# A change to a kernel

A Trainium2 kernel in Tile. Each change is traced through the code before it is run; then its result is given, and at the end why.

## The inputs

From the reference program:

~~~python
D_MODEL = 1024
BATCH = 1
SEQ = 512
DEPTH = 1
SSM_GROUP = 16
SSM_WIDTH = D_MODEL // 2
SSM_GROUPS = SSM_WIDTH // SSM_GROUP
SSM_STATE = 64
CONV_WIDTH = D_MODEL
CONV_K = 3
D_FF = 4 * D_MODEL
NORM_EPS = 1e-6
DT_MIN = 1e-3
DT_MAX = 1e-1
SPLIT_SIZES = (SSM_WIDTH, CONV_WIDTH, CONV_WIDTH, CONV_WIDTH, D_MODEL, D_MODEL)
IN_COLS = sum(SPLIT_SIZES)
SPLIT_POINTS = tuple(int(v) for v in np.cumsum(SPLIT_SIZES)[:-1])
CTX_LEN = 256
GRID_W = 64
MIX_W = D_MODEL
F_W = MIX_W // 2
F_GROUPS = 4
F_GROUP_W = F_W // F_GROUPS
DN_W = MIX_W - F_W
DN_HEADS = 4
DK = DN_W // DN_HEADS
DV = DN_W // DN_HEADS
QK_W = DN_HEADS * DK
V_W = DN_HEADS * DV
CONV_CH = 2 * QK_W + V_W
W_IN = F_W + CONV_CH + V_W + 4 * DN_HEADS
CHUNK = 64
N_GROUPS = 4
EXPERTS_PER_GROUP = 8
N_EXPERTS = N_GROUPS * EXPERTS_PER_GROUP
TOP_K = 2
D_EXPERT = D_MODEL // 2
MOE_BLOCK = 128
EPS = 1e-6
_drawn_inputs = setup_inputs
def setup_inputs(seed=0):
    out = dict(first_inputs(seed))
    for name, value in second_inputs(seed + 1).items():
        if name != "x":
            out[name + "_2"] = value
    return out
def setup_inputs(seed=0):
    import zlib
    import numpy as np
    out = dict(_drawn_inputs(seed))
    spreads = {}
    factors = {'lam_re': 64.0,
     'lam_im': 30.208,
     'log_dt': 28.752,
     'ssm_b_re': 39.779,
     'ssm_b_im': 31.544,
     'ssm_c_re': 38.712,
     'ssm_c_im': 40.552,
     'conv_b': 4.546,
     'norm_mlp_g': 2.725,
     'ctx_2': 5.347,
     'c_ctx_2': 8.0,
     'b_mod_2': 4.131,
     'norm1_g_2': 7.313,
     'onorm_g_2': 8.0,
     'norm2_g_2': 4.418,
     'b_group_2': 8.0,
     'b_router_2': 25.938,
     'final_g_2': 8.456}
    for name, (base, spread) in spreads.items():
        noise = np.random.default_rng([zlib.crc32(name.encode()), seed]).standard_normal(out[name].shape)
        drawn = base * np.exp(spread * noise) if base else spread * noise
        out[name] = __import__('jax').numpy.asarray(drawn.astype(out[name].dtype))
    for name, factor in factors.items():
        out[name] = (out[name] * factor).astype(out[name].dtype)
    return out
~~~

## The kernel

This version passes the check below. Parts that the changes do not touch are left out, as marked.

~~~python
import math
import numpy as np
from contextlib import ExitStack
from functools import partial
import concourse.bass as bass
from concourse import mybir
F32 = mybir.dt.float32
F32R = mybir.dt.float32r
BF16 = mybir.dt.bfloat16
I32 = mybir.dt.int32
AF = mybir.ActivationFunctionType
ALU = mybir.AluOpType
PSUM = bass.MemoryType.PSUM
P = 128
D = 1024
T = 512
# ... lines 17 to 22 left out
INLINE = 2
# ... lines 24 to 27 left out
def consts_np():
    f32 = np.float32
    p = np.arange(P)
    q = p % 64
    j64 = np.arange(64)
    j32 = np.arange(32)
    parts = {}
    parts["ident"] = np.eye(P)
    same = (p[:, None] // 64) == (p[None, :] // 64)
    parts["triF"] = same & (p[:, None] <= p[None, :])
    parts["triB"] = same & (p[:, None] >= p[None, :])
    parts["same"] = same
    parts["triS"] = p[:, None] < p[None, :]
    parts["mS0"] = j64[None, :] < q[:, None]
    parts["mS1"] = j64[None, :] > q[:, None]
    parts["mI0"] = j64[None, :] >= q[:, None]
    parts["mI1"] = j64[None, :] <= q[:, None]
    odd = (p // 32) % 2
    parts["qm"] = np.stack([odd - 1.0, -1.0 * odd, 1.0 - odd, odd], 1)
    parts["pm"] = np.stack([(p // 16) % 2 == 0, (p // 16) % 2 == 1], 1)
# ... lines 48 to 54 stand in the diff
        cols += v.shape[1]
    out["c_pack"] = np.concatenate([v.astype(f32) for v in parts.values()], 1)
    def cs(num, den):
        a = 2 * np.pi * ((num % den).astype(np.float64)) / den
        return np.cos(a).astype(f32), np.sin(a).astype(f32)
    c, s = cs(p[:, None] * p[None, :], P)
    out["c_dft1"] = np.concatenate([c, s], 1)
    t = np.arange(256)
    d2 = np.zeros((P, 2, 2, 2, 256), f32)
# ... lines 64 to 71 left out
class Kern:
    def __init__(self, tc, es, ins):
# ... lines 74 to 76 left out
        self.chunk = 0
# ... lines 78 to 81 left out
    def pool(self, name, bufs=1, space=None, es=None, **kw):
        es = es or self.es
        if space is None:
            return es.enter_context(self.tc.tile_pool(name=name, bufs=bufs, **kw))
        return es.enter_context(self.tc.tile_pool(name=name, bufs=bufs, space=space, **kw))
# ... lines 87 to 97 left out
    def weights(self, w, r0, kt, c0, cols):
# ... lines 99 to 102 left out
        for c in range(0, cols, P):
            H = self.wp.tile([P, 8, P], F32R, tag="wh", bufs=2, name=self.nm("wh"))
            L = self.wp.tile([P, 8, P], F32R, tag="wl", bufs=2, name=self.nm("wl"))
            nc.scalar.copy(H[:, :kt], W[:, :kt, c:c + P])
            self.lsub.tensor_sub(L[:, :kt], W[:, :kt, c:c + P], f(H[:, :kt]))
            yield H, L
    def accH(self, ps, H, aH, aL, k, sl=slice(None)):
        self.nc.tensor.matmul(ps, H[:, k], aH[:, k, sl], start=(k == 0), stop=False)
        self.nc.tensor.matmul(ps, H[:, k], aL[:, k, sl], start=False, stop=False)
    def acc3(self, ps, H, L, aH, aL, kt, sl=slice(None), begun=False):
# ... lines 113 to 117 left out
    def dense(self, w, aH, aL, consume, c0, ncols, r0=0, kt=8, fill=0, begun=()):
        m = 0
        for c in range(c0, c0 + ncols, 256):
            for H, L, *b in begun[m:] or self.weights(w, r0, kt, c, 256):
                ps = b[0] if b else self.pp.tile([P, T], F32, tag="acc", bufs=3, name=self.nm("acc"))
# ... lines 123 to 126 left out
    def split(self, src, H, L):
        self.nc.scalar.copy(H, src)
        self.nc.vector.tensor_sub(L, src, f(H))
    def rsqrt(self, out, v, w, q, scale, eps):
        V = self.nc.vector
        V.tensor_scalar(w, v, scale * 64 / 9, eps * 64 / 9, op0=ALU.mult, op1=ALU.add)
        V.tensor_scalar(out.bitcast(I32), w.bitcast(I32), -0.5, 1597463007.0, op0=ALU.mult, op1=ALU.add)
# ... lines 134 to 136 left out
        V.scalar_tensor_tensor(out, q, 5.0, out, op0=ALU.add, op1=ALU.mult)
        V.tensor_mul(q, out, out)
        V.scalar_tensor_tensor(q, q, -4.5 / 64, w, op0=ALU.mult, op1=ALU.mult)
        V.scalar_tensor_tensor(out, q, 1.5, out, op0=ALU.add, op1=ALU.mult)
# ... lines 141 to 144 left out
    def spread(self, ps, r, nt):
        nc = self.nc
        pt = self.pp.tile([P, T], F32, tag="tp", bufs=1, name=self.nm("tp"))
        nc.tensor.transpose(pt[:nt, :P], r, self.ident)
        rt = self.cp.tile([4, P], F32, tag="rt", bufs=2, name=self.nm("rt"))
        nc.vector.tensor_copy(rt[:nt], pt[:nt, :P])
        for t in range(nt):
            nc.tensor.matmul(ps[:, t * P:(t + 1) * P], self.ident[:nt, t:t + 1].broadcast_to([nt, P]), rt[:nt],
# ... lines 153 to 155 left out
    def exp_small(self, pool, out, x, shape, tag):
# ... lines 157 to 160 left out
        ki = pool.tile(shape, I32, tag=tag + "i", name=self.nm("ei"))
# ... lines 162 to 179 left out
    def setup(self):
# ... lines 181 to 189 left out
        ni = COFF["ident"][1]
        assert COFF["ident"][0] == 0
        nc.gpsimd.dma_start(pk[:, :ni], ins["c_pack"][:, :ni])
        self.c = {k: pk[:, o:o + n] for k, (o, n) in COFF.items()}
        self.ident = self.c["ident"]
# ... lines 195 to 197 left out
    def vectors(self):
# ... lines 199 to 218 left out
        ni = COFF["ident"][1]
# ... lines 220 to 226 left out
        pt = self.pp.tile([P, T], F32, tag="tp", bufs=1, name=self.nm("tp"))
        nc.tensor.transpose(pt[:, :32], lr, self.ident[:32, :32])
        nc.vector.tensor_copy(self.lam, pt[:, :32])
        tes.close()
    def transpose(self, out, in_, eng=None):
        nc = self.nc
        pt = self.pp.tile([P, T], F32, tag="tp", bufs=1, name=self.nm("tp"))
        nc.tensor.transpose(pt[:, :P], in_, self.ident)
        (eng or nc.vector).tensor_copy(out, pt[:, :P])
# ... lines 236 to 240 left out
    def to_cols(self, xt, take):
        for k in range(KD):
            pt = self.pp.tile([P, T], F32, tag="acc", bufs=3, name=self.nm("acc"))
            for t in range(4):
                self.nc.tensor.transpose(pt[:, t * P:(t + 1) * P], xt[:, t, k * P:(k + 1) * P], self.ident)
# ... lines 246 to 264 left out
    def s5_prep(self, kp, sp):
# ... lines 266 to 272 left out
        for g2 in range(2):
            src = ins["log_dt"][0].rearrange("(j g) -> g j", g=2)[g2:g2 + 1, :]
            nc.sync.dma_start(ldt[64 * g2:64 * g2 + 64, :], src.to_broadcast([64, 16]))
        V = nc.vector
# ... lines 277 to 281 left out
        V.tensor_scalar(k, k, MAGIC, None, op0=ALU.subtract)
# ... lines 283 to 289 left out
        V.tensor_scalar(q, r, 0.25, None, op0=ALU.mult)
# ... lines 291 to 295 left out
        V.scalar_tensor_tensor(s4, s4, 1.0, q, op0=ALU.add, op1=ALU.mult)
# ... lines 297 to 301 left out
        V.tensor_scalar(c4, c4, 1.0, None, op0=ALU.add)
# ... lines 303 to 331 left out
        abB = ab.unsqueeze(1).broadcast_to(FS)
        V.tensor_tensor(fa, abB, f(ph).unsqueeze(2).broadcast_to(FS), op=ALU.mult)
        V.tensor_scalar(fb, fa, MAGIC, MAGIC, op0=ALU.add, op1=ALU.subtract)
        V.tensor_sub(fa, fa, fb)
        V.tensor_tensor(fb, abB, pl.unsqueeze(2).broadcast_to(FS), op=ALU.mult)
# ... lines 337 to 348 left out
        qrB, qiB = (a.unsqueeze(2).broadcast_to(BS) for a in (qr, qi))
# ... lines 350 to 373 left out
    def s5(self, sp, u, zH, zL):
        nc = self.nc
        V, G = nc.vector, nc.gpsimd
        S = [P, T]
        def t(tag, bufs=1):
            return sp.tile(S, F32, tag=tag, bufs=bufs, name=self.nm(tag))
        st = {}
        for j in range(16):
            fr = t("fr")
            n = t("m1")
            V.tensor_tensor(fr.rearrange("p (a b) -> p a b", b=16),
                            self.fa[:, j, :32].unsqueeze(2).broadcast_to([P, 32, 16]),
# ... lines 386 to 435 left out
    def block1(self):
        nc, ins = self.nc, self.ins
        V, A = nc.vector, nc.scalar
        B = [P, KD, T]
# ... lines 440 to 465 left out
        cH = ap_.tile(B, F32R, tag="D", name="cH")
        cL = ap_.tile(B, F32R, tag="E", name="cL")
        cw, cb = self.v["conv_w"], self.v["conv_b"]
# ... lines 469 to 507 left out
        lp = tp = self.pool("late", es=aes)
# ... lines 509 to 511 left out
            s = tp.tile([P, T], F32, tag="sg", bufs=2, name=self.nm("sg"))
# ... lines 513 to 520 left out
        mH = ap_.tile(B, F32R, tag="D", name="mH")
        mL = ap_.tile(B, F32R, tag="E", name="mL")
        def take_gs(m, ps):
            s = tp.tile([P, T], F32, tag="sg", bufs=2, name=self.nm("sg"))
# ... lines 525 to 528 left out
        self.dense(w_in, xH, xL, take_gs, 3584, D, fill=1)
# ... lines 530 to 533 left out
        self.hT = hT = hp.tile(B, F32, tag="hT", name="hT")
# ... lines 535 to 548 left out
                s = tp.tile([P, T], F32, tag="sg", bufs=2, name=self.nm("sg"))
# ... lines 550 to 564 left out
            fH = ap_.tile(B, F32R, tag="D", name=self.nm("fH"))
            fL = ap_.tile(B, F32R, tag="E", name=self.nm("fL"))
            def take_f(m, ps):
                r = tp.tile([P, T], F32, tag="sg", bufs=2, name=self.nm("sg"))
# ... lines 569 to 573 left out
                ps = self.pp.tile([P, T], F32, tag="acc", bufs=3, name=self.nm("acc"))
                nc.tensor.matmul(ps, self.ones, sq, start=True, stop=True)
                w = tp.tile([P, T], F32, tag="sg", bufs=2, name=self.nm("sg"))
# ... lines 577 to 579 left out
                s = tp.tile([P, T], F32, tag="sg", bufs=2, name=self.nm("sg"))
# ... lines 581 to 587 left out
                            s = tp.tile([P, T], F32, tag="sg", bufs=2, name=self.nm("sg"))
# ... lines 589 to 670 left out
    def gates(self, dp, aH, aL, nt, ps=None):
        nc = self.nc
        V, A = nc.vector, nc.scalar
# ... lines 674 to 676 left out
            ps = self.pp.tile([P, T], F32, tag="acc", bufs=3, name=self.nm("acc"))
# ... lines 678 to 680 left out
        pt = self.pp.tile([P, T], F32, tag="tp", bufs=1, name=self.nm("tp"))
# ... lines 682 to 684 left out
        def t_(n):
            return dp.tile(S, F32, tag=n, name=self.nm(n))
# ... lines 687 to 692 left out
        A.activation(e, e, AF.Ln, bias=1.0)
        V.scalar_tensor_tensor(g, gx, 0.0, e, op0=ALU.max, op1=ALU.add)
        V.tensor_tensor(g, g, self.ea.unsqueeze(1).broadcast_to(S), op=ALU.mult)
        V.tensor_scalar(g, g, -1.0, None, op0=ALU.mult)
        return beta, g
    def delta(self, dp, nt, kT, k_tok, v_tok, beta, g, qT, Sb, fresh, E, oT):
        nc = self.nc
        V, A, M = nc.vector, nc.scalar, nc.tensor
# ... lines 701 to 705 left out
        def t_(tag, shape, dt=F32, bufs=1):
            return dp.tile(shape, dt, tag=tag, bufs=bufs, name=self.nm(tag))
# ... lines 708 to 711 left out
        ps = q_("gc")
# ... lines 713 to 721 left out
        V.tensor_tensor(egl, gl_ps, gc, op=ALU.subtract)
# ... lines 723 to 726 left out
        pt = self.pp.tile([P, T], F32, tag="tp", bufs=1, name=self.nm("tp"))
# ... lines 728 to 752 left out
        A.activation(Zf, Zf, AF.Exp, scale=-1.0)
# ... lines 754 to 819 left out
        D = {0: x1[:, :HT], 1: x2[:, HT:NI]}
# ... lines 821 to 828 left out
        for step in range(2):
            res = [q_("cp") for _ in range(nb2)]
            for i in range(NI):
                d, a = divmod(i, HT)
                for par in range(2):
                    src = slice(64 * par + 32 * (1 - d), 64 * par + 32 * (1 - d) + 32)
# ... lines 835 to 857 left out
        for d in range(2):
            u4 = U[:, d].rearrange("p (h t) j -> p h t j", t=nt)
            def sc(a):
# ... lines 861 to 963 left out
        ps = self.pp.tile([P, T], F32, tag="tp", bufs=1, name=self.nm("tp"))
# ... lines 965 to 967 left out
        pt = self.pp.tile([P, T], F32, tag="q", bufs=4, name=self.nm("pt"))
# ... lines 969 to 972 left out
        pt = self.pp.tile([P, T], F32, tag="tp", bufs=1, name=self.nm("tp"))
# ... lines 974 to 978 left out
        pt = self.pp.tile([P, T], F32, tag="tp", bufs=1, name=self.nm("tp"))
# ... lines 980 to 984 left out
        V, A = nc.vector, nc.scalar
# ... lines 986 to 1026 left out
            ps = self.pp.tile([P, T], F32, tag="acc", bufs=3, name=self.nm("acc"))
# ... lines 1028 to 1052 left out
    def x_path(self):
        nc, ins = self.nc, self.ins
        V, A, M, Q = nc.vector, nc.scalar, nc.tensor, nc.gpsimd
        B = [P, KD, T]
        nt = 4
        hT, hp = self.hT, self.hp
# ... lines 1059 to 1068 left out
            return self.pp.tile([P, T], F32, tag="acc", bufs=3, name=self.nm("acc"))
# ... lines 1070 to 1073 left out
        ps = acc_()
# ... lines 1075 to 1083 left out
        r1, e_ = (self.cp.tile([P, 4], F32, name=n) for n in ("r1", "s1"))
# ... lines 1085 to 1087 left out
        first = [(*hl, acc_()) for hl in self.weights(w, 0, 8, 1024, 256)]
# ... lines 1089 to 1108 left out
        def conv(tile_i, ps, out):
# ... lines 1110 to 1118 left out
            for n in range(nt_):
                A.activation(dg[:, n], self.ident, AF.Copy, scale=cols[n])
# ... lines 1121 to 1123 left out
        def behind(i, end):
            last = []
            def take(m, ps):
                y = y_()
                conv(i + m, ps, y)
                if last:
                    end(*last.pop())
                last.append((m, y))
                if m == 3:
                    end(*last.pop())
            return take
        def end_k(m, y):
            A.activation(y, y, AF.Silu)
            self.unit(y, kT[:, m], k_tok, nt, m)
        sq_ = dp.tile([P, 16], F32, name="ssq")
        def end_q(m, y):
            A.activation(qT[:, m], y, AF.Silu)
# ... lines 1141 to 1144 left out
        def end_v(m, y):
            A.activation(y, y, AF.Silu)
            self.tok(y, v_tok, nt, m)
        beta, g = self.gates(dp, xH, xL, nt, gps)
        self.rsqrt(r1, e_, *self.small4()[1:], 1.0 / D, 1e-6)
        pb = self.pp.tile([P, T], F32, tag="q", bufs=4, name=self.nm("bc"))
        self.spread(pb, r1, nt)
        for k in range(KD):
            V.scalar_tensor_tensor(hT[:, k], hT[:, k], gF[:, k:k + 1], pb, op0=ALU.mult, op1=ALU.mult)
        nc.scalar.dma_start(x2d, hT)
        E = hp.tile([P, 8, T], F32, tag="hT", name="E")
        late, Sb = {}, [self.S0]
        def oT_():
            late["o"] = dp.tile([P, 4, T], F32, tag="qT", name="oT")
            Sb.append(dp.tile([P, 8, P], F32, tag="pad0", name="S1"))
# ... lines 1160 to 1166 left out
        def take_z(m, ps):
            A.activation(zd[:, m], ps, AF.Silu)
        takes = {"k": (1024, behind(4, end_k)), "q": (512, behind(0, end_q)), "z": (2048, take_z),
                 "v": (1536, behind(8, end_v))}
        for part in ORDER.split():
            if len(part) == 3:
                c0, take = takes[part[0]]
                m0 = int(part[1])
                self.dense(w, xH, xL, lambda m, ps: take(m0 + m, ps), c0 + P * m0, P * int(part[2]),
                           begun=first if part[:2] == "k0" else ())
# ... lines 1177 to 1188 left out
        self.dense(w, xH, xL, lambda m, ps: A.copy(fT[:, m], ps), 0, 512)
# ... lines 1190 to 1196 left out
        for m in range(4):
# ... lines 1198 to 1202 left out
            for b in range(2):
# ... lines 1204 to 1211 left out
                A.copy(FH[:, 2 * b:2 * b + 2], pv)
# ... lines 1213 to 1238 left out
        on = self.v["onorm_g_2"]
        r, w_, q_ = self.small4(16)
        for t in range(nt):
            sq = y_()
            A.activation(sq, o_tok[:, t], AF.Square)
            V.tensor_reduce(w_[:, 4 * t:4 * t + 4], sq.rearrange("p (h e) -> p h e", h=4), axis=mybir.AxisListType.X,
# ... lines 1245 to 1248 left out
        for t in range(nt):
            o4 = o_tok[:, t].rearrange("p (h e) -> p h e", h=4)
            V.tensor_tensor(o4, o4, r[:, 4 * t:4 * t + 4].unsqueeze(2).broadcast_to([P, 4, P]), op=ALU.mult)
        for h in range(4):
            pt = self.pp.tile([P, T], F32, tag="q", bufs=4, name=self.nm("ot"))
            for t in range(nt):
                M.transpose(pt[:, t * P:(t + 1) * P], o_tok[:, t, h * P:(h + 1) * P], self.ident)
# ... lines 1256 to 1266 left out
        self.acc = rp.tile([P, 4, D], F32, name="x3")
# ... lines 1268 to 1272 left out
        gd = self.dr.tile([2, D], F32, name="gd")
# ... lines 1274 to 1279 left out
        ps = self.pp.tile([P, T], F32, tag="tp", bufs=1, name=self.nm("tp"))
        for k in range(KD):
            M.matmul(ps[:, :36], mx[:, 24 + k:25 + k].broadcast_to([P, P]), self.wr[:, k], start=(k == 0), stop=(k == KD - 1))
        V.tensor_add(self.br, self.br, ps[:, :36])
        V.tensor_tensor(self.wr, self.wr, G2.unsqueeze(2).broadcast_to([P, 8, 36]), op=ALU.mult)
        lt_ps = self.pp.tile([P, T], F32, tag="q", bufs=4, name="lt")
        def take_2(m, ps):
# ... lines 1287 to 1296 left out
            if m % 4 == 3:
                for t in range(4):
                    ps = self.pp.tile([P, T], F32, tag="q", bufs=4, name=self.nm("x3"))
                    for k in range(4):
                        M.transpose(ps[:, k * P:(k + 1) * P], hs[m - 3 + k][:, t * P:(t + 1) * P], self.ident)
                    A.copy(self.acc[:, t, P * (m - 3):P * (m + 1)], ps)
        self.dense(ins["w_out_2"][0], mO, mOl, take_2, 0, D, r0=512, kt=4)
        ps = acc_()
# ... lines 1305 to 1310 left out
    def route(self, lt_ps, r2):
        nc, ins = self.nc, self.ins
        V, A, M = nc.vector, nc.scalar, nc.tensor
        rp = self.rp
        self.xmd = self.dr.tile([T + 1, D], F32, name="xmd")
        es = ExitStack()
        self.ew.append(self.pool("ewb", reuse_waits="tile"))
        self.lp = lp = self.pool("lists")
        self.rank = lp.tile([P, 4, 32], F32, name="rank")
        self.vals = vals = lp.tile([P, 4, 16, 6], F32R, name="vals")
        self.toks = lp.tile([P, 4, 2], F32R, name="toks")
        self.extra = lp.tile([1, 33], I32, name="extra")
        self.both = lp.tile([1, 16], I32, name="both")
# ... lines 1324 to 1328 left out
        for h in range(2):
            A.copy(lt[:, 256 * h:256 * h + 256], lt_ps[64 * h:64 * h + 36, :256])
        lg_ps = self.pp.tile([P, T], F32, tag="tp", bufs=1, name="lg")
        for t in range(4):
            M.transpose(lg_ps[:, 36 * t:36 * t + 36], lt[:, t * P:(t + 1) * P], self.ident[:36, :36])
        for t in range(4):
            A.activation(self.rows[t].rearrange("q (h k p) -> q h k p", h=2, k=4),
                         self.acc[:, t].rearrange("q (h p k) -> q h k p", h=2, k=4), AF.Copy, scale=r2[:, t:t + 1])
# ... lines 1337 to 1341 left out
        def t_(*shape, dt=F32):
            cnt[0] += 1
            return xp.tile([P, *shape], dt, name=f"rt{cnt[0]}")
        L = t_(4, 36)
        V.tensor_tensor(L, lg_ps[:, :144].rearrange("p (t c) -> p t c", c=36),
                        r2.unsqueeze(2).broadcast_to([P, 4, 36]), op=ALU.mult)
        V.tensor_tensor(L, L, self.br.unsqueeze(1).broadcast_to([P, 4, 36]), op=ALU.add)
        X = mybir.AxisListType.X
        iota = self.c["iota"]
        def bc(a, n):
            return a.unsqueeze(2).broadcast_to([P, 4, n])
        def first_max(a, n):
            m, q, pm, oh = t_(4), t_(4, n), t_(4), t_(4, n)
            V.tensor_reduce(m, a, axis=X, op=ALU.max)
            V.tensor_tensor(q, a, bc(m, n), op=ALU.is_equal)
            V.scalar_tensor_tensor(q, q, -100.0, iota[:, :n].unsqueeze(1).broadcast_to([P, 4, n]),
                                   op0=ALU.mult, op1=ALU.add)
            V.tensor_reduce(pm, q, axis=X, op=ALU.min)
            V.tensor_tensor(oh, q, bc(pm, n), op=ALU.is_equal)
            return m, oh
        def softmax(a, m, n):
# ... lines 1363 to 1365 left out
            V.tensor_reduce(s, e, axis=X, op=ALU.add)
# ... lines 1367 to 1369 left out
        def pick(e, oh, n):
            q, s = t_(4, n), t_(4)
            V.tensor_mul(q, e, oh)
            V.tensor_reduce(s, q, axis=X, op=ALU.add)
# ... lines 1374 to 1378 left out
        ogB = og.unsqueeze(3).broadcast_to(S4)
        V.tensor_tensor(el, L[:, :, 4:].rearrange("p t (g e) -> p t g e", g=4), ogB, op=ALU.mult)
        V.tensor_reduce(elg, el.rearrange("p t g e -> p t e g"), axis=X, op=ALU.add)
# ... lines 1382 to 1386 left out
        def spread(a, b):
            V.tensor_tensor(a.rearrange("p t (g e) -> p t g e", g=4), ogB, b.unsqueeze(2).broadcast_to(S4), op=ALU.mult)
        V.tensor_add(oh12, o1, o2)
        spread(mk, oh12)
        V.tensor_copy(self.toks, self.c["tok"].unsqueeze(2).broadcast_to([P, 4, 2]))
        V.tensor_copy(vals[:, :, :, 0], self.c["tok"].unsqueeze(2).broadcast_to([P, 4, 16]))
# ... lines 1393 to 1403 left out
        V.tensor_scalar(ov, ov, MAGIC, MAGIC, op0=ALU.add, op1=ALU.subtract)
        V.tensor_scalar(ov, ov, 0.0, None, op0=ALU.max)
        V.tensor_copy(self.extra[:, :32], ov)
        V.tensor_reduce(q, ov, axis=X, op=ALU.max)
# ... lines 1408 to 1420 left out
        V.tensor_tensor(w12, o1, bc(p1, 8), op=ALU.mult)
        V.tensor_tensor(e2, o2, bc(p2, 8), op=ALU.mult)
# ... lines 1423 to 1425 left out
        v4 = vals.rearrange("p t (b a) v -> p t a b v", a=2)
# ... lines 1427 to 1429 left out
        V.tensor_scalar(tk, self.c["tok"], -float(T), None, op0=ALU.add)
        V.tensor_tensor(d2, s4[:, :, :, 0], s4[:, :, :, 1], op=ALU.add)
        for a in range(2):
            V.scalar_tensor_tensor(v4[:, :, a, :, 1], d2[:, :, a], float(T), bc(tk, 8), op0=ALU.mult, op1=ALU.add)
# ... lines 1434 to 1439 left out
    def moe(self, out):
        nc, ins, tc = self.nc, self.ins, self.tc
        V, A, M = nc.vector, nc.scalar, nc.tensor
        X = mybir.AxisListType.X
        mp = self.pool("moe", reuse_waits="tile")
        pp = self.pool("mps", space=PSUM)
        acc = self.acc
        wg, wu, wd = (ins[f"w_{n}_2"][0] for n in ("gate", "up", "down"))
        iota = self.c["iota"]
        r1 = self.rp.tile([P, 4, 512], F32, tag="h3a", name="moe1")
# ... lines 1450 to 1456 stand in the diff
            return pp.tile([P, 512], F32, tag=tag, bufs=bufs, name=self.nm(tag))
        def expert(i):
            return i % 4 * 8 + i // 4
        def chunk(name, dt=F32):
            c = self.chunk % NW
            self.chunk += 1
            return self.ew[c >= NA].tile([P, 2048], dt, tag=f"ew{c}", name=self.nm(name))
        def load(i):
            e = expert(i)
            ts = []
            for w, k0, n in ((wu, 0, 4), (wg, 0, 4), (wu, 4, 4), (wg, 4, 4), (wd, 0, 2), (wd, 2, 2)):
                tl = chunk("ew")
                if UNGATED < self.chunk <= NW:
                    A.copy(tl[0:1, 0:1], go)
                nc.sync.dma_start(tl.rearrange("p (k c) -> p k c", k=n),
                                  w[e, k0 * P:(k0 + n) * P].rearrange("(k p) c -> p k c" if n == 2 else "(p k) c -> p k c", p=P))
                ts.append(tl.rearrange("p (k c) -> p k c", k=n))
            return ts
        def onehot(p):
            oh = t_("oh", [P, 4, P], F32R, 2, self.lp)
            V.tensor_tensor(oh.rearrange("p t (e s) -> p t e s", e=2),
                            iota[:, :64].unsqueeze(1).unsqueeze(1).broadcast_to([P, 4, 2, 64]),
                            ranks(p).unsqueeze(3).broadcast_to([P, 4, 2, 64]),
                            op=ALU.is_equal)
            return oh
        def per_slot(oh, v):
            pw = p_("cb", 3)
            for t in range(4):
                M.matmul(pw[:, :v.shape[-1]], oh[:, t], v[:, t], start=(t == 0), stop=(t == 3))
            return pw
# ... lines 1487 to 1493 stand in the diff
            return idx
        def listed(pw, n, tag):
            w = t_("wv" + tag, [P, 2, 3], F32, 4)
            V.tensor_scalar(w[:, :, 0:3:2], pw[:, 0:2].unsqueeze(1).broadcast_to([P, 2, 2]), float(T), None, op0=ALU.add)
            V.tensor_reduce(w[:, :, 1], pw[:, 2:6].rearrange("p (e v) -> p e v", e=2), axis=X, op=ALU.add)
            for b in range(0, P, 2 * n):
                V.tensor_copy(w[b + n:b + 2 * n, 0], w[b:b + n, 0])
                V.tensor_copy(w[b:b + n, 1], w[b + n:b + 2 * n, 1])
# ... lines 1502 to 1518 stand in the diff
            return w, targets(w, 64, "")
        def columns():
            for hf in range(2):
                ps = p_("xt", 2)
                for k in range(4):
                    kk = 4 * hf + k
                    M.transpose(ps[:, k * P:(k + 1) * P], xt[:, kk * P:(kk + 1) * P], self.ident)
                for k in range(4):
# ... lines 1527 to 1533 stand in the diff
                if k >= start:
                    for fn in between[:3 if k < 6 else 1 if k == 6 else 0]:
                        fn()
                        between.remove(fn)
# ... lines 1538 to 1553 stand in the diff
            dn = p_("dn", 1)
            for q in range(4):
                for j in range(2):
                    M.matmul(dn[64 * j:64 * j + 64], hT[:, q], ws[4 + q // 2][:, q % 2, 512 * j:512 * j + 512],
                             start=(q == 0), stop=(q == 3), tile_position=(0, 64 * j), skip_group_check=True)
            self.turn = 4 - self.turn
            y = r1[:, self.turn]
            V.scalar_tensor_tensor(y, dn, wsl, m5, op0=ALU.mult, op1=ALU.mult)
            return y
        def down(ws, hT, wsl, idf, yy, tag=""):
            y = outputs(ws, hT, wsl)
            for j in range(2):
                cs = slice(512 * j, 512 * j + 512)
                a, b = slice(64 * j, 64 * j + 64), slice(64 - 64 * j, P - 64 * j)
                A.copy(yy[a, cs], y[a])
                V.tensor_sub(yy[b, cs], y[a], f(yy[a, cs]))
            oT = t_("oh" + tag, [P, T], F32R) if tag else t_("oh", [P, T], F32R, 2, self.lp)
            V.tensor_scalar(oT, iota, idf, None, op0=ALU.is_equal)
            return oT, yy
        def combined(es):
            def part(j, t):
                cs = slice(512 * j, 512 * j + 512)
                ps = p_("cb", 3)
                for n, (oT, yy) in enumerate(es):
                    M.matmul(ps, oT[:, t * P:(t + 1) * P], yy[:, cs], start=(n == 0), stop=(n == len(es) - 1))
                V.tensor_add(acc[:, t, cs], acc[:, t, cs], ps)
            return [partial(part, j, t) for j in range(2) for t in range(4) if es]
        def places(rank, o, n, tag):
            oh = t_("oh" + tag, [P, 4, P], F32R)
            ne = rank.shape[2]
            rk = t_("rk" + tag, [P, 4, ne])
            V.tensor_scalar(rk, rank, -float(o), None, op0=ALU.add)
            S_ = [P, 4, ne, n]
            for r in range(0, P, ne * n):
                V.tensor_tensor(oh[:, :, r:r + ne * n].rearrange("p t (e s) -> p t e s", e=ne),
                                iota[:, :n].unsqueeze(1).unsqueeze(1).broadcast_to(S_),
                                rk.unsqueeze(3).broadcast_to(S_), op=ALU.is_equal)
# ... lines 1591 to 1597 stand in the diff
                M.transpose(ps[:, 64 * k:64 * k + 64], xt1[r:r + 64, k * P:k * P + P], self.ident[r:r + 64, r:r + 64])
            return ps
        def normed(ps, xb):
            S_ = [P, 8, 64]
            V.tensor_tensor(xb, ps.rearrange("p (k s) -> p k s", k=8), self.gs[:, 0].unsqueeze(2).broadcast_to(S_), op=ALU.mult)
            V.tensor_tensor(xb, xb, self.gs[:, 1].unsqueeze(2).broadcast_to(S_), op=ALU.add)
            return xb
        def block_up(ws, xb, h):
            gu = p_("dn", 1)
            for k in range(8):
                for o in range(4):
                    j, c = divmod(o, 2)
                    M.matmul(gu[32 * o:32 * o + 32, :256], xb[:, k, 32 * h:32 * h + 32],
                             ws[2 * (k // 4) + j][:, k % 4, 256 * c:256 * c + 256],
                             start=(k == 0), stop=(k == 7), tile_position=(0, 32 * o), skip_group_check=True)
            sb, hb = (t_(n, [P, 256])[:64] for n in ("sb", "hb"))
            A.activation(sb, gu[64:, :256], AF.Silu)
            V.tensor_mul(hb, gu[:64, :256], sb)
            return hb
        def block_down(ws, w, hb, h, sx):
            pt = p_("tr", 1)
            for c in range(2):
                M.transpose(pt[:, c * 64:c * 64 + 64], hb[:, c * P:c * P + P], self.ident[:64, :64])
            hT = t_("hTb", [P, 4, 32])
            V.tensor_copy(hT.rearrange("p (c h) s -> p h c s", h=2), pt[:, :P].rearrange("p (h c s) -> p h c s", h=2, c=2))
            dn = p_("dn", 1)
            for q in range(4):
                for o in range(4):
                    M.matmul(dn[32 * o:32 * o + 32, :256], hT[:, q], ws[4 + q // 2][:, q % 2, 256 * o:256 * o + 256],
# ... lines 1627 to 1629 left out
            if sx is not None:
                scatter(sx, yb, 4)
                return
            yH = t_("hb", [P, 256], F32R)
            A.copy(yH, yb)
            for o in range(4):
                cs, a = slice(256 * o, 256 * o + 256), slice(32 * o, 32 * o + 32)
                A.copy(yyb[32 * h:32 * h + 32, cs], yb[a])
                V.tensor_sub(yyb[64 + 32 * h:96 + 32 * h, cs], yb[a], f(yH[a]))
        def more(p, pw):
            idx, w = index(pw, "1"), listed(pw, 32, "1")
            at = t_("at", [P, 1], bufs=3)
            V.tensor_scalar(at, pw[:, 0:1], float(T), None, op0=ALU.add)
            nx = nc.values_load(self.both[0:1, p:p + 1], min_val=0, max_val=28,
                                engines=[mybir.EngineType.Pool])
            with tc.If(nx > 0):
                gather(xt1[:64], idx[:64])
            return w, at, targets(w, 32, "1") if p < 15 else None
        def further(pw):
            w = listed(pw, 64, "2")
            idx = t_("idx2", [64, 2], I32, 2, self.lp)
            V.tensor_copy(idx, w[:64, :, 0])
            return idx, w
        def rows2(far, h):
            gather(xt1[64:], far[0][:, h:h + 1])
# ... lines 1655 to 1663 stand in the diff
            return nc.values_load(self.extra[0:1, e:e + 1], min_val=0, max_val=14, **kw)
        def longer(i, ws, nx, first, xb, far):
            w, sx = first[0], first[2]
            if sx is not None:
                sx = sx[:, i % 2:i % 2 + 1]
            with tc.If(nx > 0):
                with tc.If(nx > 1) as more_:
                    hb = block_up(ws, xb, i % 2)
                    wide_up(ws)
                    block_down(ws, w[:, i % 2], hb, i % 2, sx)
                    wide_down(ws, far[1][:, i % 2])
                    with ExitStack() as ies:
                        for b in range(1, INLINE):
                            ies.enter_context(tc.If(nx > 1 + 2 * b))
                            far = further(per_slot(places(ranks(i // 2), 96 + 64 * b, 64, "b"), vals(i // 2)))
                            rows2(far, i % 2)
                            wide_up(ws)
                            wide_down(ws, far[1][:, i % 2])
                with more_.Else():
                    block_down(ws, w[:, i % 2], block_up(ws, xb, i % 2), i % 2, sx)
# ... lines 1684 to 1686 left out
        with tc.high_priority():
            ohs = [onehot(p) for p in range(2)]
            pw = per_slot(ohs[0], self.toks)
            gather(xt, index(pw, ""))
            go = t_("go", [1, 1])
            A.copy(go, xt[0:1, 0:1])
        w0 = listed(per_slot(ohs[0], vals(0)), 64, "")
        wv = [(w0, targets(w0, 64, ""))]
        nc.scalar.dma_start(m5[:64], self.mod5[:, :512].to_broadcast([64, 512]))
        nc.scalar.dma_start(m5[64:], self.mod5[:, 512:].to_broadcast([64, 512]))
# ... lines 1697 to 1699 left out
        yyb, yx = t_("yyb", [P, D], F32R), t_("rows3", [P, D], F32R, pool=self.rp)
        for j in range(2):
            V.tensor_scalar(yyb[:, 512 * j:512 * j + 512], iota, 0.0, None, op0=ALU.mult)
            A.activation(xt1[:, 512 * j:512 * j + 512], iota, AF.Copy, scale=0.0)
        columns()
        oh1, oh2 = places(ranks(0), 64, 32, "b"), places(ranks(0), 96, 64, "2")
        firsts, far = [], None
        def ahead():
            nonlocal far
# ... lines 1709 to 1715 stand in the diff
            if h == 0 and p < 14:
                oh = onehot(p + 2)
# ... lines 1718 to 1750 stand in the diff
                else:
                    pw2 = per_slot(oh2, vals(p + 1))
            w, sx = wv[p]
            if p < 15:
# ... lines 1755 to 1761 stand in the diff
            elif i == 29:
# ... lines 1763 to 1796 stand in the diff
                cs = slice(512 * j, 512 * j + 512)
                parts[4 * j + t]()
                A.activation(sq[:, cs], acc[:, t, cs], AF.Square, accum_out=s2[:, t, j:j + 1])
            if t % 2:
                ss, r, w, q = (mp.tile([P, 2], F32, name=f"f{n}{t}") for n in "srwq")
                V.tensor_add(ss, s2[:, t - 1:t + 1, 0], s2[:, t - 1:t + 1, 1])
                self.rsqrt(r, ss, w, q, 1.0 / D, 1e-6)
                rr[t - 1], rr[t] = r[:, 0:1], r[:, 1:2]
        for t in range(4):
            a = acc[:, t]
# ... lines 1807 to 1809 left out
            else:
                V.scalar_tensor_tensor(a, a, rr[t], fg, op0=ALU.mult, op1=ALU.mult)
            (nc.sync, nc.scalar)[t % 2].dma_start(out[t * P:(t + 1) * P, :], a)
    def run(self, out):
        self.ppes = ExitStack()
# ... lines 1815 to 1821 stand in the diff
        self.ppes.close()
        self.moe(out)
_INS = ["x", "norm_mix_g", "w_in", "b_in", "lam_re", "lam_im", "log_dt", "ssm_b_re", "ssm_b_im", "ssm_c_re",
        "ssm_c_im", "ssm_d", "w_glu_a", "w_glu_b", "conv_w", "conv_b", "w_conv_out", "w_out", "norm_mlp_g", "w_ff1",
        "w_ff2", "norm_final_g", "c_2", "ctx_2", "c_ctx_2", "w_mod_2", "b_mod_2", "norm1_g_2", "w_in_2", "conv_w_2",
# ... lines 1827 to 1832 left out
def kernel(**inputs):
# ... lines 1834 to 1838 left out
    data = {n: np.ascontiguousarray(inputs[n]) for n in _INS}
    data.update(CONSTS)
    for name, a in data.items():
        arrays[f"in_{name}_dram"] = a
        ins[name] = nc.dram_tensor(f"in_{name}_dram", a.shape, mybir.dt.from_np(a.dtype), kind="ExternalInput").ap()
# ... lines 1844 to 1848 left out
~~~

## The check

Each version is built for the chip and then run in the instruction-level simulator with its race detector on. The run must end, and the outputs must be finite and agree with the reference within bounds. A version can fail by a data race, a semaphore race, a deadlock, NaN or inf, wrong values, a read of memory that it has not written, or a refusal by the build. The simulator fills memory that was never written with NaN and refuses most reads of bytes that still belong to an earlier tile. Tile gives a tile its slot at its first write; tiles of one tag take their slots in the order in which the code first writes them, while other ready work may be reordered; a deadlock over slots is found when the kernel is built.

## Change 1, to the kernel above

~~~diff
--- before.py
+++ after.py
@@ -48,7 +48,7 @@
     parts["ab"] = np.tile(np.concatenate([np.arange(32) * 16, np.arange(16)]), (P, 1))
     parts["iota"] = np.tile(np.arange(T), (P, 1))
     parts["tok"] = np.stack([p + P * t - T for t in range(4)], 1)
-    parts["sc"] = np.stack([4 * T + p // 64, 2 * (p % 64), 8 * T + p // 32, 4 * (p % 32)], 1)
+    parts["sc"] = np.stack([4 * T + p // 64, 8 * T + p // 32], 1)
     out, off, cols = {}, {}, 0
     for k, v in parts.items():
         off[k] = (cols, v.shape[1])
@@ -1450,7 +1450,7 @@
         yr = self.rp.tile([P, 2, D], F32R, tag="h3b", name="moey")
         xt, xs, xt1 = (self.rp.tile([P, D], F32, tag=f"rows{t}", name=f"moe2{t}") for t in range(3))
         xs = xs.rearrange("p (k s) -> p k s", k=8)
-        m5, sg, hid = r1[:, 0], r1[64:, 2], r1[:64, 2]
+        m5 = r1[:, 0]
         def t_(tag, shape, dt=F32, bufs=1, pool=mp):
             return pool.tile(shape, dt, tag=tag, bufs=bufs, name=self.nm(tag))
         def p_(tag, bufs):
@@ -1487,7 +1487,7 @@
         def gather(out_, idx):
             nc.gpsimd.indirect_dma_start(
                 out=out_, out_offset=None, in_=self.xmd,
-                in_offset=bass.IndirectOffsetOnAxis(ap=idx, axis=0))
+                in_offset=bass.IndirectOffsetOnAxis(ap=idx, axis=0), bounds_check=T - 1, oob_is_err=False)
         def index(pw, tag):
             idx = t_("idx" + tag, [P, 1], I32, 2, self.lp)
             V.tensor_scalar(idx, pw[:, 0:1], float(T), None, op0=ALU.add)
@@ -1502,17 +1502,16 @@
             return w
         def targets(w, n, tag):
             m = P // n
-            base, own = (self.c["sc"][:, m - 2 + i:m - 1 + i] for i in range(2))
-            q, a = (t_(x + tag, [P, 2]) for x in ("tq", "ta"))
+            a = t_("ta" + tag, [P, 2])
             sx = t_("sx" + tag, [P, 2], I32, 4)
-            V.scalar_tensor_tensor(q, w[:, :, 2], float(T), own.broadcast_to([P, 2]), op0=ALU.is_equal, op1=ALU.mult)
             V.tensor_scalar(a, w[:, :, 2], -float(T), float(m), op0=ALU.add, op1=ALU.mult)
-            V.scalar_tensor_tensor(sx, a, base, q, op0=ALU.add, op1=ALU.add)
+            V.tensor_scalar(sx, a, self.c["sc"][:, m // 2 - 1:m // 2], None, op0=ALU.add)
             return sx
         def scatter(sx, src, m):
             nc.gpsimd.indirect_dma_start(
                 out=self.yd.rearrange("r (m c) -> (r m) c", m=m),
-                out_offset=bass.IndirectOffsetOnAxis(ap=sx, axis=0), in_=src, in_offset=None)
+                out_offset=bass.IndirectOffsetOnAxis(ap=sx, axis=0), in_=src, in_offset=None,
+                bounds_check=2 * T * m - 1, oob_is_err=False)
         def fetch(pw):
             gather(xt, index(pw, ""))
             w = listed(pw, 64, "")
@@ -1527,7 +1526,7 @@
                     kk = 4 * hf + k
                     A.activation(xs[:, kk], ps[:, k * P:(k + 1) * P], AF.Identity, scale=self.gs[:, 0, kk:kk + 1],
                                  bias=self.gs[:, 1, kk:kk + 1])
-        def gate_up(ws, xs, s0, tag="gu", bufs=1, between=(), start=4):
+        def gate_up(ws, xs, s0, gh, tag="gu", bufs=1, between=(), start=4):
             gu = p_(tag, bufs)
             between = list(between)
             for k in range(8):
@@ -1538,16 +1537,16 @@
                 for j in range(2):
                     M.matmul(gu[64 * j:64 * j + 64], xs[:, k, s0:s0 + 64], ws[2 * (k // 4) + j][:, k % 4],
                              start=(k == 0), stop=(k == 7), tile_position=(0, 64 * j), skip_group_check=True)
-            A.activation(sg, gu[64:], AF.Silu)
-            V.tensor_mul(hid, gu[:64], sg)
+            A.activation(gh[64:], gu[64:], AF.Silu)
+            V.tensor_mul(gh[:64], gu[:64], gh[64:])
             for fn in between:
                 fn()
-        def hidden(first=V.tensor_copy):
+        def hidden(gh, put=V.tensor_copy):
             pt = p_("tr", 1)
             for q in range(4):
-                M.transpose(pt[:, q * 64:(q + 1) * 64], hid[:, q * P:(q + 1) * P], self.ident[:64, :64])
+                M.transpose(pt[:, q * 64:(q + 1) * 64], gh[:64, q * P:(q + 1) * P], self.ident[:64, :64])
             hT = t_("hT", [P, 4, 64])
-            for q, put in ((0, first), (2, V.tensor_copy)):
+            for q in (0, 2):
                 put(hT[:, q:q + 2], pt[:, 64 * q:64 * q + 128].rearrange("p (k s) -> p k s", k=2))
             return hT
         def outputs(ws, hT, wsl):
@@ -1591,7 +1590,8 @@
             return oh
         def ranks(p):
             return self.rank[:, :, expert(2 * p):expert(2 * p) + 9:8]
-        xb1 = r1[:, 3].rearrange("p (k s) -> p k s", k=8)
+        gh, gh2 = r1[:, 2], t_("gh2", [P, 512])
+        xb1 = t_("xb1", [P, 8, 64])
         def prepare(r):
             ps = p_("xt", 2)
             for k in range(8):
@@ -1655,9 +1655,9 @@
         def vals(p):
             return self.vals[:, :, p]
         def wide_up(ws):
-            gate_up(ws, normed(prepare(64), t_("xb2", [P, 8, 64])), 0, "cb", 3)
+            gate_up(ws, normed(prepare(64), t_("xb2", [P, 8, 64])), 0, gh2, "cb", 3)
         def wide_down(ws, w):
-            for fn in combined([down(ws, hidden(), w[:, 1:2], w[:, 0:1], yx, "b")]):
+            for fn in combined([down(ws, hidden(gh2), w[:, 1:2], w[:, 0:1], yx, "b")]):
                 fn()
         def length(i, **kw):
             e = expert(i)
@@ -1709,7 +1709,25 @@
             wv.append(fetch(per_slot(ohs[1], vals(1))))
             firsts.append(more(0, per_slot(oh1, vals(0))))
             far = further(per_slot(oh2, vals(0)))
-        pair = []
+        def read_back(tl, t):
+            for j in range(2):
+                V.tensor_add(acc[:, t], acc[:, t], tl[:, j])
+        def longest():
+            last = 1 + 2 * INLINE
+            with tc.If(most > last):
+                for i in range(32):
+                    nx = length(i)
+                    with tc.If(nx > last):
+                        ws = load(i)
+                        rc = t_("rc", [P, 4, 2])
+                        V.tensor_scalar(rc, ranks(i // 2), -32.0 * last, None, op0=ALU.add)
+                        with tc.For_i(last, nx, 2):
+                            V.tensor_scalar(rc, rc, -64.0, None, op0=ALU.add)
+                            far = further(per_slot(places(rc, 0, 64, "b"), vals(i // 2)))
+                            rows2(far, i % 2)
+                            wide_up(ws)
+                            wide_down(ws, far[1][:, i % 2])
+        pair, back = [], []
         nx = length(0, engines=engs)
         for i in range(32):
             p, h = divmod(i, 2)
@@ -1718,33 +1736,33 @@
             ws = load(i)
             if i == 31:
                 for t in range(4):
-                    tl = chunk("yd").rearrange("p (c d) -> p c d", c=2)
-                    nc.sync.dma_start(tl, self.yd[:2 * T].rearrange("(c t p) d -> t p c d", c=2, p=P)[t])
-                    for j in range(2):
-                        V.tensor_add(acc[:, t], acc[:, t], tl[:, j])
+                    if t == 3:
+                        longest()
+                    back.append(chunk("yd").rearrange("p (c d) -> p c d", c=2))
+                    nc.sync.dma_start(back[t], self.yd.rearrange("(c t p) d -> t p c d", c=2, p=P)[t])
+                for t in range(2):
+                    read_back(back[t], t)
             if i:
                 with tc.If(length(i, engines=[mybir.EngineType.Pool]) > 1):
                     rows2(far, h)
             if h and p < 15:
                 oh2 = places(ranks(p + 1), 96, 64, "2")
-            if h == 0 and 0 < p < 15:
-                oh1 = places(ranks(p + 1), 64, 32, "b")
-            gate_up(ws, xs, 64 * h, between=combined(pair) if i == 31 else [] if i else [ahead],
-                    start=4 if i else 1)
+            gate_up(ws, xs, 64 * h, gh, between=[] if i else [ahead], start=4 if i else 1)
             if i == 0:
                 with tc.If(length(0, engines=[mybir.EngineType.Pool]) > 1):
                     rows2(far, 0)
-                oh1 = places(ranks(1), 64, 32, "b")
+                xb = normed(prepare(0), xb1)
             nx0, nx = nx, length(i + 1, engines=engs) if i < 31 else None
-            pw = pw1 = pw2 = None
-            if h == 0:
+            longer(i, ws, nx0, firsts[p], xb, far)
+            if h == 0 and p < 15:
+                oh1 = places(ranks(p + 1), 64, 32, "b")
+            pw = pw1 = pw2 = ps = None
+            if h and p < 15:
+                columns()
                 ps = prepare(0)
-            else:
-                if p < 15:
-                    columns()
                 if p < 14:
                     pw = per_slot(oh, vals(p + 2))
-            hT = hidden(V.tensor_copy if h else A.copy)
+            hT = hidden(gh, A.copy)
             if p < 15:
                 if h == 0:
                     pw1 = per_slot(oh1, vals(p + 1))
@@ -1755,7 +1773,7 @@
                 scatter(sx[:, h:h + 1], outputs(ws, hT, w[:, h, 1:2]), 2)
             else:
                 pair.append(down(ws, hT, w[:, h, 1:2], w[:, h, 0:1], yr[:, h]))
-            if h == 0:
+            if ps:
                 xb = normed(ps, xb1)
             if pw:
                 wv.append(fetch(pw))
@@ -1763,34 +1781,20 @@
                 nc.scalar.dma_start(xt, ins["final_g_2"].rearrange("(a d) -> a d", a=1).to_broadcast([P, D]))
             if pw1:
                 firsts.append(more(p + 1, pw1))
-            now = far
             if pw2:
                 far = further(pw2)
-            if i == 31:
+            if i == 29:
                 most = nc.values_load(self.extra[0:1, 32:33], min_val=0, max_val=14)
-            longer(i, ws, nx0, firsts[p], xb, now)
             if i == 31:
                 ob = t_("oh2", [P, T], F32R)
                 V.tensor_scalar(ob, iota, firsts[p][1], None, op0=ALU.is_equal)
                 pair.append((ob, yyb))
+                for t in range(2, 4):
+                    read_back(back[t], t)
         mes.close()
-        last = 1 + 2 * INLINE
-        with tc.If(most > last):
-            for i in range(32):
-                nx = length(i)
-                with tc.If(nx > last):
-                    ws = load(i)
-                    rc = t_("rc", [P, 4, 2])
-                    V.tensor_scalar(rc, ranks(i // 2), -32.0 * last, None, op0=ALU.add)
-                    with tc.For_i(last, nx, 2):
-                        V.tensor_scalar(rc, rc, -64.0, None, op0=ALU.add)
-                        far = further(per_slot(places(rc, 0, 64, "b"), vals(i // 2)))
-                        rows2(far, i % 2)
-                        wide_up(ws)
-                        wide_down(ws, far[1][:, i % 2])
         fg, sq = xt, xs.rearrange("p k s -> p (k s)")
         s2 = mp.tile([P, 4, 2], F32, name="s2")
-        parts = combined(pair[1:])
+        parts = combined(pair)
         rr = [None] * 4
         for t in range(4):
             for j in range(2):
@@ -1815,7 +1819,7 @@
         self.es.enter_context(self.ppes)
         self.dr = self.pool("dram", space=bass.MemoryType.DRAM)
         self.mod5 = self.dr.tile([1, D], F32, name="mod5")
-        self.yd = self.dr.tile([2 * T + 64, D], F32, name="yd")
+        self.yd = self.dr.tile([2 * T, D], F32, name="yd")
         self.setup()
         self.block1()
         self.x_path()
~~~

### Trace

1. Hunks, in order.
 - `sc` shrinks from four columns to two.
 - `sg` and `hid` go as views; `m5` stays.
 - `gather` gets `bounds_check=T - 1`.
 - `targets` drops `q` and `own`; `scatter` gets `bounds_check=2 * T * m - 1`.
 - `gate_up` and `hidden` take `gh`.
 - `gh = r1[:, 2]`, with new tiles `gh2` (2 KiB) and `xb1` (2 KiB).
 - The wide path uses `gh2`.
 - New `read_back` and `longest`, the latter holding the `most > last` block that used to follow the loop.
 - At i = 31 the `yd` chunks, `longest()` and `read_back` are interleaved.
 - `longer` moves before `hidden`; `prepare(0)`, `columns` and `oh1` move.
 - `most` is loaded at i = 29.
 - `combined(pair)` is done whole at the end.
 - `yd` loses 64 rows.

2. Targets. The `pw` column 1 sums `d2*T + tok - T`, where `tok` is already token - T, so a filled slot has token + d2*T - 2T and `listed` adds T.
 - For m = 2, `a` = 2(token + d2*T - 2T). Adding 4T + p//64 gives 2(token + d2*T) + p//64, between 0 and 4T - 1.
 - An empty slot has w = T, so a = 0 and the target is 4T or 4T + 1. The bound is 2*512*2 - 1 = 2047, so it is dropped.
 - For m = 4, `m // 2 - 1` = 1 picks 8T + p//32; empty slots give 4096 and up, against a bound of 4095.
 - The two columns and `yd` of 1024 rows agree. This closes on arithmetic.

3. Gather. An empty slot has index `pw + T` = 512, above T - 1 = 511, so its row of `xt` is not fetched; before, row T of `xmd` was.
 - Question: who writes those rows of `xt` before `columns()` transposes all 128? `xt` is a new tile of tag `rows0`, and its first printed write is `gather(xt, index(pw, ""))` at the start.
 - 1024 assignments over 32 experts average 32 for 64 slots, so empty slots exist.
 - `xt1` is zeroed by `A.activation(xt1..., scale=0.0)`; for `xt` no such line is printed, though lines 1684 to 1686 are left out.
 - `A.copy(go, xt[0:1, 0:1])` reads one element only.
 - If nothing in those lines fills `xt`, unfetched rows still hold the earlier tile's bytes. This stays open as a possible fault met in simulation.

4. `gh` views. `A.activation(gh[64:], gu[64:], AF.Silu)` then `V.tensor_mul(gh[:64], gu[:64], gh[64:])`: one PSUM input, one SBUF input, the same partitions as the old `sg` and `hid`. `hidden(gh, ...)` now runs after `longer`, so the value must survive it. `wide_up` writes `gh2`, and `block_up` writes `sb` and `hb`. Closed by `gh2`.

5. `xb` and `far` order.
 - At i = 0, `ahead` fills `firsts[0]` and `far` inside `gate_up`, and then `prepare(0)` makes `xb`.
 - At i = 1, `longer(1)` reads `xb` of pair 0, then `ps = prepare(0)` reads the rows that `more(1, pw1)` gathered at i = 0, and `xb = normed(ps, xb1)` follows.
 - `far` is replaced only at the end of an odd i, after `longer` used it, so losing `now` is harmless.
 - For `idx2` with two slots, one pair uses far, inner, inner, next far. The third comes after `rows2(far, 1)`, the last read of the first. Closed.
 - For i = 31 neither `columns` nor `prepare(0)` runs, and `xb` of pair 15 dates from i = 29. Closed.

6. `most` at i = 29 reads `self.extra`, written in `route`. It is used at i = 31. Closed.

7. The i = 31 block, traced in chunk numbers. Assume no other calls to `chunk`.
 - `load(0)` to `load(31)` take 6 each, so `load(31)` takes chunks 186 to 191.
 - Then t = 0, 1, 2 append `back[0]`, `back[1]`, `back[2]`, chunks 192, 193, 194, each followed by its `dma_start`.
 - At t = 3 `longest()` runs first. In Python its `for i in range(32)` traces 32 calls of `load(i)`, so 192 more chunks, 195 to 386. Only then is `back[3]` made.
 - The tag is `f"ew{c}"` with `c = self.chunk % NW`. Each chunk is 2048 fp32 = 8 KiB per partition, and the Trainium skill gives about 208 KiB usable, so NW cannot pass 26. The 192 chunks go round every tag at least seven times.
 - The pool calls print no `bufs`, and `pool` defaults to 1, at least for `ewb`. The pool below NA is not printed, but even two slots per tag would be passed by seven rounds.

8. Does a reader of the `back` tiles come before `longest`? No. The loop `for t in range(2): read_back(back[t], t)` stands after the whole t loop. `read_back(back[2], 2)` stands after `longer(31)`. So all of `back[0..2]` are live when a chunk inside `longest` needs their slots.

9. Could the scheduler run those reads early and free the slots? `read_back` is `V.tensor_add(acc[:, t], acc[:, t], tl[:, j])`. Inside `longest`, `wide_down` runs `combined`, whose `part(j, t)` does `V.tensor_add(acc[:, t, cs], acc[:, t, cs], ps)` for every t and both halves. These are earlier in the code, so `read_back(back[0], 0)` depends on them.
 - The chain is: a later `load` in `longest` needs the slot of `back[0]`. That slot is freed by `read_back(back[0], 0)`. That add needs `acc` from `longest`, including expert 31's additions, which come behind that load.
 - The `If` is also one discrete unit, so the add cannot go inside it. The chain closes on itself.

10. The same test for the weights of expert 31. `ws` comes from `load(31)` before `longest`, and its last chunks are read by `outputs(ws, hT, ...)` after it.
 - Those matmuls write a tile of tag `dn`, `p_("dn", 1)`. `longest` reaches the same tag through `wide_down`, `down` and `outputs`, and tiles of one tag are first written in code order, so expert 31's `dn` comes after those of `longest`.
 - `longest` needs the slots of `ws[4]` and `ws[5]`, which only that later work frees. This is a second cycle, independent of `back`.

11. Does the runtime condition save it? With `most` at 5 or less the body would be skipped on the chip. The slots, however, are assigned when the kernel is built, for the traced body, whatever the value. In the old version the block stood after the loop, with every weight and `yd` chunk already read, so no tile lived across it.

12. Remaining places.
 - `combined(pair)` covers pair[0], pair[1] and the `ob` entry; the old loop ran `combined(pair)` (pair[0] alone) inside `gate_up(31)` and then `combined(pair[1:])`, the same three terms in all.
 - The space growth is 4 KiB for `gh2` and `xb1`; the total cannot be formed from the printed lines.
 - `sc` as a [P,1] fp32 scalar operand is legal on the Vector engine.

13. Weighing. The slot cycle of steps 7 to 10 is there on every schedule and met at the build. The unfetched rows of `xt` in step 3 would be met only in simulation. The space growth is a small unknown. The forecast is a deadlock over the `ew` slots, found when the kernel is built.

Verdict before the run: it deadlocks (chance of passing: 4 in 100).

### Result

The version deadlocked.

~~~text
DeadlockException: Deadlock detected!
Tile wv2_3642_23760 (needed by I-23708, BassTileConditionalBlock from kernel.py::1717) is waiting for a slot of tag 'wv2' of pool 'moe' (bufs=4); only 1 of that tag's slots is held (by wv2_3559_23265), but this control-flow block can't start until as many are free as its body uses.
If the tiles on a line above must be live at the same time, raise bufs= for their tag or give some of them another tag.
  line 1849, in kernel: with tile.TileContext(nc) as tc:
~~~

## Trying a fix

The block at line 1717 is `with tc.If(most > last):` in `longest`. Its 32 traced calls of `further` go round all four `wv2` slots, so it cannot start until all are free. One is held, by `wv2_3559_23265`: likely the `far` made for pair 15 at i = 29, whose last reader is `wide_down(ws, far[1][:, i % 2])` in `longer(31)`. The change's `longest()` under `if t == 3:` precedes that reader, which adds to `acc` after it. The block can follow every reader of `far`, `back` and expert 31's `ws`; more `wv2` slots alone would leave the `ew` cycles of steps 7 to 10. After `mes.close()` serves. Step 3's rows of `xt` also need a write, since the bounded gather skips them and no printed line fills them.

~~~diff
--- before.py
+++ after.py
@@ -1688,4 +1688,6 @@
             ohs = [onehot(p) for p in range(2)]
             pw = per_slot(ohs[0], self.toks)
+            for j in range(2):
+                A.activation(xt[:, 512 * j:512 * j + 512], iota, AF.Copy, scale=0.0)
             gather(xt, index(pw, ""))
             go = t_("go", [1, 1])
@@ -1737,6 +1739,4 @@
             if i == 31:
                 for t in range(4):
-                    if t == 3:
-                        longest()
                     back.append(chunk("yd").rearrange("p (c d) -> p c d", c=2))
                     nc.sync.dma_start(back[t], self.yd.rearrange("(c t p) d -> t p c d", c=2, p=P)[t])
@@ -1793,4 +1793,5 @@
                     read_back(back[t], t)
         mes.close()
+        longest()
         fg, sq = xt, xs.rearrange("p k s -> p (k s)")
         s2 = mp.tile([P, 4, 2], F32, name="s2")
~~~

After the loop `far`, the four `back` tiles and expert 31's weights have all had their last reads, so `longest` finds their slots free. `pair` keeps two `oh` tiles and one `oh2` across it, tags that its body does not use. Zeroed `xt` makes empty slots finite, and they meet zero weights. The four `yd` chunks beside six weight chunks rest on the unprinted NW. The bounded indirect transfers remain the main risk. Chance of passing: 77 in 100.

The patched version passed the check.

The pass confirms the later place of `longest()`; the patched version was not run on a chip. This cures the fault. It gives up part of the change: the block no longer stands before the fourth `yd` read. "Step 3's rows of `xt` also need a write" was a guess at left-out lines: the run did not test that fill alone, so the need is not shown.

## Why change 1 failed

The rule comes from the message: a control-flow block starts only when as many slots of a tag are free as its body uses, so a tile that is read after the block, and that its body does not itself use, must not hold one of them. Before the change the block stood after the loop, when `far` for pair 15 had no reader left. That `far` is the only `wv2` tile written before the new place of the block and read after it, which agrees with the one held slot. By the printed code, `back` and expert 31's `ws` stand in the way of the new place too, because the chunks of `longest` go round their tags.

On a chip. The build stops while the instructions are being ordered, so no program exists and nothing reaches a chip.

The trace in hindsight. Steps 7 to 10 decided it: the block was moved in front of live readers. The tag was another one, though. Step 13's "deadlock over the `ew` slots" is not the one reported; the message names `wv2`. Step 5 counted `idx2` in the loop only and never followed `far` across `longest`.

The `ew` cycle agrees with the code, but no run showed it alone; in the patched version the moved block removes it together with the reported one.

Step 11 is false in "so no tile lived across it": `combined(pair[1:])` read `pair` tiles after the old block.

The pass settles the unsummed space. It leaves step 3's doubt about unfetched `xt` rows open, because the patched version fills them first. Step 3 rested on left-out lines, and step 7 bounded the unprinted `NW`.

To carry over. When a conditional block that rotates through tagged tiles moves to an earlier place, list every tile still to be read after it, and compare each one's tag and `bufs` with what the traced body uses, small index and weight tiles as well as the large buffers.
